# A change to a kernel

A Trainium2 kernel in raw Bass. Each change is traced through the code before it is run; then its result is given, and at the end why.

## The inputs

From the reference program:

~~~python
D_MODEL = 1024
BATCH = 1
SEQ = 256
DEPTH = 1
HEAD_DIM = 64
FOX_HEADS = D_MODEL // 2 // HEAD_DIM
RWKV_HEADS = D_MODEL // 2 // HEAD_DIM
FOX_WIDTH = FOX_HEADS * HEAD_DIM
RWKV_WIDTH = RWKV_HEADS * HEAD_DIM
D_MIX = FOX_WIDTH + RWKV_WIDTH
Q_BLOCK = 128
RMS_EPS = 1e-6
LNX_EPS = 64e-5
DECAY_LORA = max(32, int(round(1.8 * D_MODEL ** 0.5 / 32)) * 32)
ICLR_LORA = max(32, int(round(1.8 * D_MODEL ** 0.5 / 32)) * 32)
GATE_LORA = max(32, int(round(0.6 * D_MODEL ** 0.8 / 32)) * 32)
FOX_SPLITS = [FOX_WIDTH, FOX_WIDTH, FOX_WIDTH, FOX_WIDTH, FOX_HEADS, FOX_HEADS, FOX_HEADS]
RWKV_SPLITS = [RWKV_WIDTH, RWKV_WIDTH, RWKV_WIDTH, DECAY_LORA, ICLR_LORA, GATE_LORA]
FOX_COLS = sum(FOX_SPLITS)
RWKV_COLS = sum(RWKV_SPLITS)
D_IN_PROJ = FOX_COLS + RWKV_COLS
FORGET_BIAS_MEAN = 3.0
N_EXPERTS = 64
N_GROUPS = 8
TOPK_GROUPS = 4
TOP_K = 6
D_EXPERT = 256
D_SHARED = 256
ROUTED_SCALE = 2.5
EXPERT_BLOCK = 256
GROUP_HEADS = 4
N_GROUPS_2 = 4
N_IN = sum(IN_SIZES)
def setup_inputs(seed=0):
    out = dict(first_inputs(seed))
    for name, value in second_inputs(seed + 1).items():
        if name != "x":
            out[name + "_2"] = value
    return out
def setup_inputs(seed=0):
    import zlib
    import numpy as np
    out = dict(_drawn_inputs(seed))
    spreads = {}
    factors = {'fox_qn_g': 3.002,
     'fox_kn_g': 3.23,
     'rw_decay_up': 12.095,
     'mlstm_norm_2': 3.22,
     'hgrn_norm_2': 3.206,
     'ffn_conv_b_2': 8.0,
     'fox_on_g': 3.223,
     'rw_lnx_g': 3.026,
     'rw_lnx_b': 5.112}
    for name, (base, spread) in spreads.items():
        noise = np.random.default_rng([zlib.crc32(name.encode()), seed]).standard_normal(out[name].shape)
        drawn = base * np.exp(spread * noise) if base else spread * noise
        out[name] = jnp.asarray(drawn.astype(out[name].dtype))
    for name, factor in factors.items():
        out[name] = (out[name] * factor).astype(out[name].dtype)
    return out
~~~

## The kernel

This version passes the check below. Parts that the changes do not touch are left out, as marked.

~~~python
import math
from contextlib import ExitStack
import concourse.bass as bass
# ... lines 4 to 9 stand in the diff
P = 128
T = 2
D = 1024
KT = D // P
BANK = 512
# ... lines 15 to 18 left out
DECAY_R, ICLR_R, GATE_R = 64, 64, 160
RW_COLS = 3 * W1 + DECAY_R + ICLR_R + GATE_R
EXPERTS, GROUPS, TOP_GROUPS, TOP_K = 64, 8, 4, 6
# ... lines 22 to 27 stand in the diff
(M_Q, M_K, M_V, M_O) = (i * GW for i in range(4))
M_I, M_F = 4 * GW, 4 * GW + GH
(C_B, C_C, C_H, A_Q, A_K, A_V, H_Q, H_F, H_I, H_G) = (4 * GW + 2 * GH + i * GW for i in range(10))
# ... lines 31 to 41 left out
def shape_constants():
    row = np.arange(P)[:, None]
# ... lines 44 to 51 left out
    strict, incl = f(row < col), f(row <= col)
    c["wkv_mask"] = f(np.concatenate([strict, incl, strict, incl], 1))
    lv = []
    for level in range(LEVELS):
        n = 1 << level
        lv.append(((row // (2 * n)) == (col // (2 * n))) & ((row // n) % 2 == 1) & ((col // n) % 2 == 0))
    c["level"] = f(np.concatenate(lv, 1))
# ... lines 59 to 64 stand in the diff
    c["tril_strict"] = f(row > col)
    lt, span = [], []
    for level in range(LEVELS):
        n = 1 << level
        lt.append(lv[level].T)
        same = (row // (2 * n)) == (col // (2 * n))
        up_r, up_c = (row // n) % 2 == 1, (col // n) % 2 == 1
# ... lines 72 to 97 left out
def build(nc, A, consts, out):
    def load_cols(name, lo, n):
        return A[name].rearrange("(k p) n -> p k n", p=P)[:, :, lo:lo + n]
    def bcast(ap1d):
        return bass.AP(ap1d.tensor, ap1d.offset, [[0, P], [1, ap1d.shape[-1]]])
# ... lines 103 to 108 stand in the diff
        RING = 2
        ring = sb("ring", [P, RING, KT * BANK + BANK])
        x = sb("x", [P, T, D])
        xn = sb("xn", [P, T, D])
        xT = sb("xT", [P, KT, T * P])
        mod = sb("mod", [P, 3, D])
        gain = sb("gain", [P, 2, D])
        small = sb("small", [P, 64])
        ones = sb("ones", [1, P])
        cst = {}
        for name in CONST_0:
            cst[name] = sb("c_" + name, list(consts[name].shape))
        tmp = sb("tmp", [P, D])
        silu_c = sb("silu_c", [P, KT, P])
        ones_pp = sb("ones_pp", [P, P])
        SH, SC, GT = range(3)
# ... lines 125 to 129 left out
        gate_up = sb("gate_up", [P, 2, BANK], rw_stack)
# ... lines 131 to 181 left out
        rel = sb("rel", [BUCKETS + 1, GH], p2_stack)
        for name in CONST_2:
            cst[name] = sb("c_" + name, list(consts[name].shape), p2_stack)
# ... lines 185 to 203 stand in the diff
        ms = sb("ms", [P, 28, T * GH], mix_stack)
        e_row = sb("e_row", [GH, 2, T * P], mix_stack)
        qT2 = sb("qT2", [P, 2, T * P], mix_stack)
# ... lines 207 to 239 left out
        bank = [ctx.enter_context(nc.psum_tensor(f"bank{i}", [P, BANK], F32)) for i in range(8)]
        w_full = [sem(f"w_full{i}") for i in range(RING)]
        w_used = sem("w_used")
# ... lines 243 to 246 left out
        sc_mm = sem("sc_mm")
        sc_evac = sem("sc_evac")
# ... lines 249 to 265 left out
        vec_chain = sem("vec_chain")
# ... lines 267 to 287 left out
        u_evac = sem("u_evac")
        state_ready = sem("state_ready")
        y_ready = sem("y_ready")
# ... lines 291 to 304 stand in the diff
        rel_made = sem("rel_made")
        rel_mm = sem("rel_mm")
        rel_copied = sem("rel_copied")
# ... lines 308 to 339 left out
        def job(kind, w, lo, n, kt=KT, bias=None):
            dst = lambda slot: ring[:, slot, 0:kt * n].rearrange("p (k n) -> p k n", k=kt)
# ... lines 342 to 348 left out
        for which, h in ADA_FIRST:
# ... lines 350 to 352 left out
        for lo, n in FOX_JOBS + RW_JOBS:
            job("in", "w_in", lo, n)
        for which, h in ADA_GATE:
            job("ada", "ada_w", which * D + h * BANK, BANK, bias="ada_b")
        for which, h in ADA_FIRST:
# ... lines 358 to 362 left out
        for lo in range(0, IN2, BANK):
# ... lines 364 to 369 left out
        for i in range(FF_JOBS):
            job("ffn", "w_ffn_in_2", i * 256, 256)
            dst = lambda slot, lo=0: ring[:, slot, 0:KT * BANK].rearrange("p (k n) -> p k n", k=KT)[:, :, lo:lo + 256]
# ... lines 373 to 390 left out
        J_IN2 = J_GATE2 + 2
# ... lines 392 to 398 left out
        def after(j, t=0):
# ... lines 400 to 406 left out
        SC_CUMF = 0
        SC_FOX = 1
        SC_LORA = SC_FOX + HEADS
# ... lines 410 to 416 stand in the diff
        SC_X = SC_HG + 3 * (LEVELS + 1)
        TP_H2 = TP_Y + 4
        TP_IN2 = TP_H2 + 4
# ... lines 420 to 429 left out
        def slot(h):
# ... lines 431 to 434 left out
        block = ctx.enter_context(nc.Block())
        @block.sync
        def _(sp):
            def stream(first, last):
                for j in range(first, last):
                    if j >= RING:
                        sp.wait_ge(w_used, j - RING + 1)
# ... lines 442 to 460 stand in the diff
            sp.wait_ge(store_done, 16)
        @block.scalar
        def _(act):
            chain = [0]
            def link(ins):
                chain[0] += 1
                ins.then_inc(act_chain, 1)
                act.wait_ge(act_chain, chain[0])
            rstd_n = [0]
            def rstd(dst, src):
                rstd_n[0] += 1
                act.wait_ge(inv_var, rstd_n[0])
                act.activation(dst, src, ACT.Sqrt).then_inc(rstd_done, 1)
            def lin_copy(j, t, dst):
                act.wait_ge(lin_mm, after(j, t))
                act.activation(dst, bank[outputs[(j, t)] % 2][:, 0:jobs[j][2]], ACT.Copy).then_inc(lin_evac, 1)
# ... lines 477 to 481 left out
            act.dma_start(small[:, 0:KT], A["c"]).then_inc(c_loaded, 16)
            act.dma_start(x[:, :, :], A["x"].rearrange("(t p) d -> p t d", p=P)).then_inc(x_loaded, 16)
            act.dma_start(gain[:, 0, :], bcast(A["norm1_g"])).then_inc(gain_loaded[0], 16)
            act.dma_start(gain[:, 1, :], bcast(A["norm2_g"])).then_inc(gain_loaded[1], 16)
            for name in CONST_0 + CONST_1:
                act.dma_start(cst[name][:, :], consts[name]).then_inc(const_loaded, 16)
            for i, name in enumerate(("fox_qn_g", "fox_kn_g", "fox_on_g")):
                act.dma_start(fxp[:, i, :], bcast(A[name])).then_inc(par_loaded, 16)
            act.dma_start(forget_b[:, :], bcast(A["fox_forget_b"])).then_inc(par_loaded, 16)
            act.dma_start(mu[:, :], bcast(A["rw_mu"])).then_inc(par_loaded, 16)
            for i, name in enumerate(("rw_w0", "rw_a0", "rw_k_k", "rw_k_a", "rw_r_k", "rw_lnx_g", "rw_lnx_b")):
                act.dma_start(rwp[:, i, :], bcast(A[name])).then_inc(par_loaded, 16)
            act.dma_start(lora_up[0:DECAY_R, :], A["rw_decay_up"]).then_inc(par_loaded, 16)
            act.dma_start(lora_up[DECAY_R:P, :], A["rw_iclr_up"]).then_inc(par_loaded, 16)
            act.dma_start(gate_up[:, 0, :], A["rw_gate_up"][0:P, :]).then_inc(par_loaded, 16)
            act.dma_start(gate_up[0:GATE_R - P, 1, :], A["rw_gate_up"][P:GATE_R, :]).then_inc(par_loaded, 16)
            act.wait_ge(c_loaded, 16)
            act.activation(small[:, KT:2 * KT], small[:, 0:KT], ACT.Silu).then_inc(silu_done, 1)
# ... lines 500 to 544 left out
            for t in range(T):
                act.wait_ge(sc_mm, SC_CUM + t + 1)
# ... lines 547 to 552 left out
            act.wait_ge(sc_mm, SC_CUM + 3)
            act.activation(ws[:, 2, 0:4], bank[6 + (SC_CUM + 2) % 2][:, 0:4], ACT.Exp).then_inc(rw_exp, 1)
            for t in range(T):
                act.wait_ge(u_mm, 3 * t + 1)
                act.activation(rhs_u[:, 0, :], bank[2][:, :], ACT.Copy).then_inc(u_evac, 1)
                act.wait_ge(u_mm, 3 * t + 2)
                act.activation(rhs_u[:, 1, :], bank[3][:, :], ACT.Copy).then_inc(u_evac, 1)
                act.wait_ge(u_mm, 3 * t + 3)
                act.activation(y_rw[:, t, :], bank[2][:, :], ACT.Copy).then_inc(u_evac, 1)
            rstd(ws[:, 1, :], ws[:, 0, :])
# ... lines 563 to 568 stand in the diff
            for i, name in enumerate(ROWS):
                act.dma_start(rows2[:, i, :], bcast(A[name])).then_inc(p2_loaded, 16)
            for i in range(3):
                act.dma_start(rows2[:, 3 + i, :], bcast(A["sconv_w_2"][i])).then_inc(p2_loaded, 16)
            act.dma_start(conv_w[:, :, :], A["ffn_conv_w_2"]).then_inc(p2_loaded, 16)
            act.dma_start(conv_b[:, :], A["ffn_conv_b_2"]).then_inc(p2_loaded, 16)
            act.wait_ge(rel_made, 1)
            act.dma_start(rel[0:BUCKETS, :], A["rel_bias_2"]).then_inc(p2_loaded, 16)
            for name in CONST_2:
                act.dma_start(cst[name][:, :], consts[name]).then_inc(p2_loaded, 16)
            rstd(small[:, 18:20], small[:, 16:18])
            act.wait_ge(x1_ready, 2)
            for h in range(2):
                lin_copy(J_GATE2 + h, 0, mod[:, GT, h * BANK:(h + 1) * BANK])
            act.wait_ge(xn_ready, 2)
            for i in range(2):
                act.dma_start(gain_of(i), bcast(A[GAINS[i]])).then_inc(p2_loaded, 16)
# ... lines 586 to 607 stand in the diff
                act.dma_start(hankel[:, h, :], bass.AP(row.tensor, row.offset, [list(row.ap[0]), [1, P], [1, 2 * P]]))\
                    .then_inc(rel_copied, 16)
            rstd(small[:, 18:20], small[:, 16:18])
            rstd(small[:, 18:20], small[:, 16:18])
            for j in range(N_IN2):
                lo, n = jobs[J_IN2 + j][1:3]
                for t in range(T):
                    lin_copy(J_IN2 + j, t, z2[:, t, lo:lo + n])
                if j == 2:
                    act.wait_ge(lin_evac, after(J_IN2 + j, 1))
# ... lines 618 to 621 left out
            act.wait_ge(lin_evac, after(J_IN2 + N_IN2 - 1, 1))
# ... lines 623 to 625 left out
            act.activation(z2[:, :, H_G:H_G + GW], z2[:, :, H_G:H_G + GW], ACT.Silu).then_inc(hg_act, 1)
# ... lines 627 to 651 left out
            for level in range(LEVELS + 1):
                n = SC_HG + 3 * level
                act.wait_ge(sc_mm, n + 1)
# ... lines 655 to 659 left out
            act.dma_start(mem[:, :, :], A["mem_2"].rearrange("(t p) d -> p t d", p=P)).then_inc(mem_loaded, 16)
# ... lines 661 to 682 left out
            for i in range(4):
                act.wait_ge(lin_mm, after(J_CO, i))
                act.activation(hbuf[:, i // 2, (i % 2) * BANK:(i % 2 + 1) * BANK],
                               bank[outputs[(J_CO, i)] % 2][:, :], ACT.Copy).then_inc(lin_evac, 1)
# ... lines 687 to 689 left out
            def ffn_silu(i):
# ... lines 691 to 693 left out
                act.activation(siluT[:, i % 2, :, :], convT[:, i % 2, :, :], ACT.Silu).then_inc(silu_ready, 1)
# ... lines 695 to 711 left out
        def _(pe):
            full = [0] * RING
# ... lines 714 to 742 left out
            def score_bank():
                n = sc_n[0]
                sc_n[0] += 1
                if n >= 2:
                    pe.wait_ge(sc_evac, n - 1)
                return bank[6 + n % 2]
# ... lines 749 to 762 left out
            xTk = lambda k, t: xT[:, k, t * P:(t + 1) * P]
# ... lines 764 to 823 left out
            mm.then_inc(sc_mm, 1)
            for t in range(T):
# ... lines 826 to 829 left out
                for h in range(HEADS):
# ... lines 831 to 836 left out
                    pe.matmul(b[:, 3 * P:4 * P], tt(KTT_), tt(RT_), start=True, stop=True).then_inc(sc_mm, 1)
                for g in range(2):
# ... lines 839 to 843 left out
                    mm.then_inc(sc_mm, 1)
# ... lines 845 to 879 left out
                for h in range(HEADS):
                    c = slice(h * HD, (h + 1) * HD)
                    mm = pe.matmul(bank[2][:, c], gram[:, slot(h), 2, :], V(h), start=(t == 0), stop=True,
                                   skip_group_check=True)
# ... lines 884 to 891 left out
                for h in range(HEADS):
                    c = slice(h * HD, (h + 1) * HD)
                    pe.matmul(bank[2][:, c], gram[:, slot(h), 1, :], rhs_u[:, 1, c], start=(t == 0), stop=False,
                              skip_group_check=True)
                    mm = pe.matmul(bank[2][:, c], gram[:, slot(h), 3, :], V(h), start=False, stop=True,
                                   skip_group_check=True)
                mm.then_inc(u_mm, 1)
                if t == 0:
# ... lines 900 to 905 left out
                    mm.then_inc(sc_mm, 1)
            pe.wait_ge(y_ready, 1)
            transpose_all(xn)
# ... lines 909 to 921 stand in the diff
                    mm = pe.matmul(b[:, t * EXPERTS:(t + 1) * EXPERTS], xTk(k, t), router_w[:, k, :],
                                   start=(k == 0), stop=(k == KT - 1))
# ... lines 924 to 973 stand in the diff
            pe.matmul(bank[2][0:GH, 0:3 * P], rel[:, :], cst["bucket"][:, :], start=True, stop=True).then_inc(rel_mm, 1)
            pe.wait_ge(xn_ready, 3)
            transpose_all(xn)
            pe.wait_ge(tp_evac, TP_IN2 + 4)
            for j in range(N_IN2):
                dense(J_IN2 + j, xTk, bias=True)
# ... lines 980 to 983 left out
            pe.matmul(b[:, GH:2 * GH], ones_pp[:, :], ms[:, 3, 0:GH], start=False, stop=True).then_inc(sc_mm, 1)
# ... lines 985 to 1002 left out
            def weights(h):
                pe.matmul(score_bank()[:, 0:2 * P], cst["neg_head"][:, h * P:(h + 1) * P], e_row[0:GH, 1, :],
                          start=True, stop=True).then_inc(sc_mm, 1)
                b = score_bank()
                pe.matmul(b[:, 0:2 * P], head_of(kT2, h, 0, P), head_of(qT2, h), start=True, stop=True)
                pe.matmul(b[:, 2 * P:3 * P], head_of(kT2, h, P, 2 * P), head_of(qT2, h, P, 2 * P),
                          start=True, stop=True).then_inc(sc_mm, 1)
# ... lines 1010 to 1027 left out
            def moba_scores(h):
# ... lines 1029 to 1032 left out
                pe.matmul(b[:, P:3 * P], cst["anti"][:, :], hankel[:, h, :], start=False, stop=True).then_inc(sc_mm, 1)
# ... lines 1034 to 1196 left out
            def link(ins):
                n[0] += 1
                ins.then_inc(pool_chain, 1)
                pool.wait_ge(pool_chain, n[0])
# ... lines 1201 to 1220 left out
        def _(dve):
            chain = [0]
            def link(ins):
                chain[0] += 1
                ins.then_inc(vec_chain, 1)
                dve.wait_ge(vec_chain, chain[0])
# ... lines 1227 to 1419 left out
            dve.sem_inc(sc_evac, 1)
# ... lines 1421 to 1423 left out
            for t in range(T):
# ... lines 1425 to 1427 left out
                for h in range(HEADS):
                    n = base + h
                    dve.wait_ge(sc_mm, n + 1)
                    dve.tensor_tensor(gram[:, slot(h), :, :], four(bank[6 + n % 2]),
                                      cst["wkv_mask"][:, :].rearrange("p (i c) -> p i c", i=4), ALU.mult)\
                        .then_inc(sc_evac, 1)
                for level in range(LEVELS):
                    for g in range(2):
                        hs = slice(4 * g, 4 * g + 4)
                        if level == 0:
                            n = base + HEADS + g
                            dve.wait_ge(sc_mm, n + 1)
                            link(dve.tensor_tensor(amat[:, hs, :], four(bank[6 + n % 2]), level_mask(0), ALU.mult))
                            dve.sem_inc(sc_evac, 1)
# ... lines 1442 to 1456 left out
                if t == 0:
                    n = base + HEADS + 2
                    dve.wait_ge(sc_mm, n + 1)
# ... lines 1460 to 1462 left out
                    dve.sem_inc(sc_evac, 1)
# ... lines 1464 to 1486 left out
            for j in range(2):
                for t in range(T):
# ... lines 1489 to 1491 left out
                    dve.tensor_tensor(tmp[:, 0:BANK], bank[o % 2][:, :], mod[:, GT, c], ALU.mult).then_inc(lin_evac, 1)
# ... lines 1493 to 1499 left out
            rsqrt_mean(small[:, 16:18], small[:, 16:18], D, RMS_EPS)
            dve.wait_ge(gain_loaded[1], 16)
            link(dve.scalar_tensor_tensor(mod[:, SC, :], mod[:, SC, :], 1.0, gain[:, 1, :], ALU.add, ALU.mult))
            for t in range(T):
                link(dve.scalar_tensor_tensor(xn[:, t, :], x[:, t, :], small[:, 18 + t:19 + t], mod[:, SC, :],
                                              ALU.mult, ALU.mult))
# ... lines 1506 to 1512 stand in the diff
            def top(values, n, k, mask):
                for t in range(T):
                    dve.max(best8[:, t, 0:8], values[:, t, 0:n])
# ... lines 1516 to 1535 left out
            for t in range(T):
# ... lines 1537 to 1540 left out
                link(dve.tensor_tensor(by_group(masked[:, t, :]), by_group(sel[:, t, :]), wide(gmask), ALU.mult))
                link(dve.tensor_tensor(by_group(masked[:, t, :]), by_group(masked[:, t, :]),
                                       wide(group[:, t, 0:GROUPS]), ALU.add))
            top(masked, EXPERTS, TOP_K, picked)
            for t in range(T):
                link(dve.tensor_tensor(wts[:, t, :], score[:, t, :], picked[:, t, :], ALU.mult))
# ... lines 1547 to 1565 stand in the diff
                link(dve.tensor_tensor(x[:, t, :], x[:, t, :], tmp[:, :], ALU.add))
            dve.sem_inc(x2_ready, 1)
            FINAL, MIX_PRE, MIX_POST, MEM, CROSS_PRE, CROSS_POST, FFN_PRE, FFN_POST = range(8)
            def norm_into(dst, src, g):
# ... lines 1570 to 1593 left out
            dve.wait_ge(lin_evac, after(J_IN2 + C_H // BANK + (C_H % BANK + GW > BANK), 1))
            link(dve.tensor_tensor(conv[:, 0, :, :], z2[:, :, C_C:C_C + GW], z2[:, :, C_H:C_H + GW], ALU.mult))
            dve.sem_inc(conv_prod, 1)
            dve.wait_ge(sc_mm, SC_G2 + 1)
            link(dve.tensor_copy(ms[:, 4, :], bank[6 + SC_G2 % 2][:, 0:T * GH]))
            dve.sem_inc(sc_evac, 1)
# ... lines 1600 to 1606 left out
            def pair_copy(dst):
                dve.tensor_copy(dst[:, :, :], next_tp()[:, :].rearrange("p (i c) -> p i c", i=2)).then_inc(tp_evac, 1)
# ... lines 1609 to 1637 left out
            for h in range(GH):
                n = SC_ML + 2 * h
                dve.wait_ge(sc_mm, n + 1)
# ... lines 1641 to 1645 left out
                dve.sem_inc(sc_evac, 1)
                dve.sem_inc(d_ready, 1)
                dve.wait_ge(sc_mm, n + 2)
# ... lines 1649 to 1722 left out
            for level in range(LEVELS + 1):
# ... lines 1724 to 1742 left out
                for parity in range(2):
# ... lines 1744 to 1746 left out
                    if level < LEVELS:
                        mask = cst["level_t"][:, level * P:(level + 1) * P].unsqueeze(1).broadcast_to([P, 4, P])
                        dst = a if level == 0 else tmp[:, 0:BANK].rearrange("p (i c) -> p i c", i=4)
# ... lines 1750 to 1840 left out
def kernel(**inputs):
# ... lines 1842 to 1844 left out
    arrays, A = {}, {}
    for name in INPUTS:
# ... lines 1847 to 1859 left out
        A[name] = nc.dram_tensor("in_" + name, a.shape, mybir.dt.from_np(a.dtype), kind="ExternalInput").ap()
    consts = {}
    for name, a in shape_constants().items():
        arrays["const_" + name] = a
        consts[name] = nc.dram_tensor("const_" + name, a.shape, F32, kind="ExternalInput").ap()
# ... lines 1865 to 1868 left out
~~~

## The check

Each version is built for the chip and then run in the instruction-level simulator with its race detector on. The run must end, and the outputs must be finite and agree with the reference within bounds. A version can fail by a data race, a semaphore race, a deadlock, NaN or inf, wrong values, a read of memory that it has not written, or a refusal by the build. The simulator fills memory that was never written with NaN and refuses most reads of bytes that still belong to an earlier tile.

## Change 1, to the kernel above

~~~diff
--- before.py
+++ after.py
@@ -4,6 +4,7 @@
 import numpy as np
 from concourse import mybir
 F32 = mybir.dt.float32
+I32 = mybir.dt.int32
 ALU = mybir.AluOpType
 ACT = mybir.ActivationFunctionType
 AX = mybir.AxisListType
@@ -22,6 +23,12 @@
 GROUP_SIZE = EXPERTS // GROUPS
 D_E = 256
 ROUTED_SCALE = 2.5
+CS = 64
+TH = [CS * i for i in range(T * P // CS)]
+MAX_CHUNKS = (T * P * TOP_K + EXPERTS * (CS - 1)) // CS
+MAX_QUADS = -(-MAX_CHUNKS // 4)
+NC = 4 * MAX_QUADS + 4
+UNMATCHED = 4096.0
 GH = 4
 GW = GH * HD
 IN2 = 14 * GW + 2 * GH
@@ -59,6 +66,8 @@
     half = f((row >= P // 2) & (np.arange(2)[None, :] == 0)) + f((row < P // 2) & (np.arange(2)[None, :] == 1))
     c["halves"] = half
     c["pairs"] = f((row // HD) == (col // HD))
+    idx = np.concatenate([np.arange(NC), TH, np.arange(1, CS + 1)])[None, :] + np.zeros((P, 1))
+    c["moe_idx"] = f(np.concatenate([idx, row], 1))
     c["anti"] = f(row + col == P - 1)
     causal_t = np.where(row <= col, 0.0, MASKED)
     c["causal_t"] = f(np.concatenate([causal_t, np.zeros((P, P)), causal_t], 1))
@@ -103,6 +112,8 @@
     ctx = ExitStack()
     def sb(name, shape, stack=ctx):
         return stack.enter_context(nc.sbuf_tensor(name, shape, F32))
+    def stack_i32(stack, name, shape):
+        return stack.enter_context(nc.sbuf_tensor(name, shape, I32))
     def sem(name):
         return ctx.enter_context(nc.semaphore(name))
     with ctx:
@@ -185,19 +196,45 @@
         rel_row = sb("rel_row", [GH, 3 * P], p2_stack)
         hankel = sb("hankel", [P, GH, 2 * P], p2_stack)
         moe_stack = ExitStack()
-        SLOTS = 2
         GU_W = KT * 2 * D_E
         DN_W = (D_E // P) * D
-        ew = sb("ew", [P, SLOTS, GU_W + DN_W], moe_stack)
-        router_w = sb("router_w", [P, KT, EXPERTS], moe_stack)
-        router_b = sb("router_b", [P, EXPERTS], moe_stack)
-        score = sb("score", [P, T, EXPERTS], moe_stack)
-        sel = sb("sel", [P, T, EXPERTS], moe_stack)
-        rt = sb("rt", [P, 6, T, EXPERTS], moe_stack)
-        wts = sb("wts", [P, T, EXPERTS], moe_stack)
-        silu_g = sb("silu_g", [P, T, D_E], moe_stack)
-        act_e = sb("act_e", [P, T, D_E], moe_stack)
-        act_eT = sb("act_eT", [P, T, D_E // P, P], moe_stack)
+        gu_odd = sb("gu_odd", [P, 2, GU_W], moe_stack)
+        dn = sb("dn", [P, 4, DN_W], moe_stack)
+        moe_idx = sb("moe_idx", list(consts["moe_idx"].shape), moe_stack)
+        chunk_no, thresholds = moe_idx[:, 0:NC], moe_idx[0:EXPERTS, NC:NC + len(TH)]
+        slot_no = moe_idx[:, NC + len(TH):NC + len(TH) + CS]
+        expert_no = moe_idx[0:EXPERTS, NC + len(TH) + CS:NC + len(TH) + CS + 1]
+        taken = [0]
+        def in_gu_odd(rows, *dims):
+            n = math.prod(dims)
+            a = gu_odd[0:rows, 1, taken[0]:taken[0] + n]
+            taken[0] += n
+            assert taken[0] <= GU_W
+            return a if len(dims) == 1 else a.rearrange(("p (a b) -> p a b", "p (a b c) -> p a b c")[len(dims) - 2],
+                                                        **dict(zip("ab", dims[:-1])))
+        router_w = in_gu_odd(P, KT, EXPERTS)
+        router_b = in_gu_odd(P, EXPERTS)
+        score = in_gu_odd(P, T, EXPERTS)
+        sel = in_gu_odd(P, T, EXPERTS)
+        rt = in_gu_odd(P, 6, T, EXPERTS)
+        wts = in_gu_odd(P, T, EXPERTS)
+        maskT = in_gu_odd(EXPERTS, T * P)
+        rankT = in_gu_odd(EXPERTS, T * P)
+        wtsT = in_gu_odd(EXPERTS, T * P)
+        of_chunk = in_gu_odd(EXPERTS, 2, NC)
+        rc = sb("rc", [P, 16], moe_stack)
+        place = sb("place", [P, T, NC], moe_stack)
+        weight = sb("weight", [P, T, NC], moe_stack)
+        expert_of = stack_i32(moe_stack, "expert_of", [1, NC])
+        quads_i = stack_i32(moe_stack, "quads_i", [1, 1])
+        hgT = xT[:, :, 0:P]
+        y_sb = mod[:, SC, :]
+        pick = mod[:, SH, 0:BANK].rearrange("p (b t c) -> p b t c", b=2, t=T)
+        putT = mod[:, SH, BANK:D].rearrange("p (b t c) -> p b t c", b=2, t=T)
+        silu_g = silu_c[:, 4:8, :].rearrange("p (t b) c -> p t (b c)", t=T)
+        act_e = tmp[:, 0:BANK].rearrange("p (t c) -> p t c", t=T)
+        act_eT = tmp[:, BANK:D].rearrange("p (t k c) -> p t k c", t=T, k=D_E // P)
+        put = silu_c[:, 0:4, :].rearrange("p (b t) c -> p b t c", b=2)
         moe_stack.close()
         mix_stack = ExitStack()
         z2 = sb("z2", [P, T, IN2], mix_stack)
@@ -291,14 +328,27 @@
         x1_ready = sem("x1_ready")
         router_loaded = sem("router_loaded")
         router_sig = sem("router_sig")
-        e_full = [sem(f"e_full{i}") for i in range(SLOTS)]
-        e_used = sem("e_used")
+        sh_full = sem("sh_full")
+        gu_full = [sem(f"gu_full{i}") for i in range(2)]
+        dn_full = [sem(f"dn_full{i}") for i in range(2)]
+        mixer_read = sem("mixer_read")
+        routed = sem("routed")
+        quads_ready = sem("quads_ready")
+        pick_ready = sem("pick_ready")
+        gather_mm = sem("gather_mm")
+        gather_copied = sem("gather_copied")
         gu_mm = sem("gu_mm")
         gate_act = sem("gate_act")
         act_made = sem("act_made")
         actT_mm = sem("actT_mm")
         actT_copied = sem("actT_copied")
         down_mm = sem("down_mm")
+        y_copied = sem("y_copied")
+        put_mm = sem("put_mm")
+        put_copied = sem("put_copied")
+        spread_mm = sem("spread_mm")
+        experts_added = sem("experts_added")
+        experts_copied = sem("experts_copied")
         x2_ready = sem("x2_ready")
         w_done = sem("w_done")
         p2_loaded = sem("p2_loaded")
@@ -410,7 +460,8 @@
         SC_CUM = SC_LORA + 6
         SC_GRAM = SC_CUM + 3
         SC_ROUTER = SC_GRAM + 21
-        SC_G2 = SC_ROUTER + 1
+        SC_ROUTE = SC_ROUTER + 1
+        SC_G2 = SC_ROUTE + 4
         SC_ML = SC_G2 + 1
         SC_MOBA = SC_ML + 2 * GH
         SC_HG = SC_MOBA + GH
@@ -442,19 +493,32 @@
                     for dst, src in jobs[j][4]:
                         sp.dma_start(dst(j % RING), src).then_inc(w_full[j % RING], 16)
             stream(0, J_IN2)
-            def expert(slot, gate_w, up_w, down_w):
-                dst = ew[:, slot, 0:GU_W].rearrange("p (k n) -> p k n", k=KT)
-                sp.dma_start(dst[:, :, 0:D_E], gate_w.rearrange("(k p) n -> p k n", p=P)).then_inc(e_full[slot], 16)
-                sp.dma_start(dst[:, :, D_E:2 * D_E], up_w.rearrange("(k p) n -> p k n", p=P)).then_inc(e_full[slot], 16)
-                sp.dma_start(ew[:, slot, GU_W:].rearrange("p (k n) -> p k n", k=D_E // P),
-                             down_w.rearrange("(k p) n -> p k n", p=P)).then_inc(e_full[slot], 16)
-            sp.wait_ge(e_used, 1)
-            expert(0, A["sh_w_gate"], A["sh_w_up"], A["sh_w_down"])
-            with sp.Fori(0, EXPERTS // SLOTS) as i:
-                for k in range(SLOTS):
-                    e = i * SLOTS + k
-                    sp.wait_ge(e_used, e + 1)
-                    expert((k + 1) % SLOTS, A["exp_w_gate"][e], A["exp_w_up"][e], A["exp_w_down"][e])
+            def gate_up(dst, gate_w, up_w, full):
+                dst = dst.rearrange("p (k n) -> p k n", k=KT)
+                sp.dma_start(dst[:, :, 0:D_E], gate_w.rearrange("(k p) n -> p k n", p=P)).then_inc(full, 16)
+                sp.dma_start(dst[:, :, D_E:2 * D_E], up_w.rearrange("(k p) n -> p k n", p=P)).then_inc(full, 16)
+            def down(dst, down_w, full):
+                sp.dma_start(dst.rearrange("p (k n) -> p k n", k=D_E // P),
+                             down_w.rearrange("(k p) n -> p k n", p=P)).then_inc(full, 16)
+            sp.wait_ge(mixer_read, 1)
+            gate_up(gu_odd[:, 0, :], A["sh_w_gate"], A["sh_w_up"], sh_full)
+            down(dn[:, 2, :], A["sh_w_down"], sh_full)
+            sp.wait_ge(quads_ready, 1)
+            sp.wait_ge(w_used, J_IN2)
+            quads = sp.value_load(quads_i[0:1, 0:1], min_val=1, max_val=MAX_QUADS)
+            with sp.Fori(0, quads) as i:
+                for parity in range(2):
+                    p = i * 2 + parity
+                    e = [sp.value_load(expert_of[0:1, bass.ds(i * 4 + 2 * parity + c, 1)], min_val=0,
+                                       max_val=EXPERTS - 1) for c in range(2)]
+                    sp.wait_ge(gu_mm, p + 1)
+                    for c in range(2):
+                        gate_up(ring[:, c, 0:GU_W] if parity == 0 else gu_odd[:, c, :],
+                                A["exp_w_gate"][e[c]], A["exp_w_up"][e[c]], gu_full[parity])
+                    sp.wait_ge(spread_mm, p + 2)
+                    for c in range(2):
+                        down(dn[:, 2 * parity + c, :], A["exp_w_down"][e[c]], dn_full[parity])
+            sp.wait_ge(experts_copied, 1)
             stream(J_IN2, len(jobs))
             sp.wait_ge(out_ready, 1)
             sp.dma_start(out.rearrange("(t p) d -> p t d", p=P), x[:, :, :]).then_inc(store_done, 16)
@@ -563,6 +627,7 @@
             act.wait_ge(y_ready, 1)
             act.dma_start(router_w[:, :, :], A["router_w"].rearrange("(k p) n -> p k n", p=P)).then_inc(router_loaded, 16)
             act.dma_start(router_b[:, :], bcast(A["router_bias"])).then_inc(router_loaded, 16)
+            act.dma_start(moe_idx[:, :], consts["moe_idx"]).then_inc(router_loaded, 16)
             for i, name in enumerate(GAINS):
                 if i >= 2:
                     act.dma_start(gain_of(i), bcast(A[name])).then_inc(p2_loaded, 16)
@@ -586,22 +651,43 @@
             act.wait_ge(sc_mm, SC_ROUTER + 1)
             act.activation(score[:, :, :], bank[6 + SC_ROUTER % 2][:, 0:T * EXPERTS].rearrange("p (t e) -> p t e", t=T),
                            ACT.Sigmoid).then_inc(router_sig, 1)
-            def expert_gate(u, t):
-                act.wait_ge(gu_mm, u * T + t + 1)
+            for t in range(T):
+                act.wait_ge(gu_mm, t + 1)
                 act.activation(silu_g[:, t, :], bank[4 + t][:, 0:D_E], ACT.Silu).then_inc(gate_act, 1)
-            def expert_actT(u, t):
-                act.wait_ge(actT_mm, u * T + t + 1)
+            for t in range(T):
+                act.wait_ge(actT_mm, t + 1)
                 act.activation(act_eT[:, t, :, :], bank[6 + t][:, 0:D_E].rearrange("p (k c) -> p k c", c=P),
                                ACT.Copy).then_inc(actT_copied, 1)
-            expert_gate(0, 0)
-            expert_gate(0, 1)
-            expert_actT(0, 0)
-            with act.Fori(0, EXPERTS) as e:
-                expert_actT(e, 1)
-                expert_gate(e + 1, 0)
-                expert_gate(e + 1, 1)
-                expert_actT(e + 1, 0)
-            expert_actT(EXPERTS, 1)
+            def gathered(p):
+                act.wait_ge(gu_mm, p + 2)
+                for h in range(2):
+                    act.wait_ge(gather_mm, p * 2 + h + 1)
+                    act.activation(hgT[:, 4 * h:4 * h + 4, :], bank[6 + h][:, :].rearrange("p (k c) -> p k c", c=P),
+                                   ACT.Copy).then_inc(gather_copied, 1)
+            def put_copy(p, parity):
+                act.wait_ge(put_mm, p + 1)
+                act.activation(putT[:, parity, :, :], bank[5][:, 2 * P:4 * P].rearrange("p (t c) -> p t c", t=T),
+                               ACT.Copy).then_inc(put_copied, 1)
+            gathered(0)
+            put_copy(0, 0)
+            act.wait_ge(quads_ready, 1)
+            quads = act.value_load(quads_i[0:1, 0:1], min_val=1, max_val=MAX_QUADS)
+            with act.Fori(0, quads) as i:
+                for parity in range(2):
+                    p = i * 2 + parity
+                    act.wait_ge(gu_mm, p + 3)
+                    act.activation(silu_g[:, 0, :], bank[4][:, 0:D_E], ACT.Silu).then_inc(gate_act, 1)
+                    gathered(p + 1)
+                    act.wait_ge(actT_mm, p + 3)
+                    act.activation(act_eT[:, 0, :, :], bank[5][:, 0:D_E].rearrange("p (k c) -> p k c", c=P),
+                                   ACT.Copy).then_inc(actT_copied, 1)
+                    act.wait_ge(spread_mm, p + 3)
+                    for h in range(2):
+                        act.wait_ge(down_mm, p * 2 + 1 + h)
+                        act.activation(y_sb[:, h * BANK:(h + 1) * BANK], bank[6 + h][:, :], ACT.Copy)\
+                            .then_inc(y_copied, 1)
+                    put_copy(p + 1, 1 - parity)
+            act.sem_inc(experts_copied, 1)
             act.wait_ge(hankel_made, 1)
             for h in range(GH):
                 row = rel_row[h:h + 1, :]
@@ -909,13 +995,13 @@
             pe.wait_ge(tp_evac, TP_Y + 4)
             for j in range(2):
                 dense(J_OUT + j, xTk)
-            pe.sem_inc(e_used, 1)
+            pe.sem_inc(mixer_read, 1)
             for j in range(2):
                 dense(J_GATE2 + j, cb, 1, True)
             pe.wait_ge(xn_ready, 2)
             transpose_all(xn)
             pe.wait_ge(tp_evac, TP_H2 + 4)
-            pe.wait_ge(router_loaded, 32)
+            pe.wait_ge(router_loaded, 48)
             b = score_bank()
             for t in range(T):
                 for k in range(KT):
@@ -924,50 +1010,114 @@
             mm.then_inc(sc_mm, 1)
             pe.wait_ge(lin_evac, after(J_GATE2 + 1))
             pe.wait_ge(sc_evac, SC_ROUTER + 1)
-            def gate_up_half(u, t, slot, half):
-                for k in range(half * KT // 2, (half + 1) * KT // 2):
-                    mm = pe.matmul(bank[4 + t][:, :], xTk(k, t), ew[:, slot, k * BANK:(k + 1) * BANK],
+            pe.wait_ge(sh_full, 48)
+            for t in range(T):
+                for k in range(KT):
+                    mm = pe.matmul(bank[4 + t][:, :], xTk(k, t), gu_odd[:, 0, k * BANK:(k + 1) * BANK],
                                    start=(k == 0), stop=(k == KT - 1))
-                if half:
-                    mm.then_inc(gu_mm, 1)
-            def act_transpose(u, t):
-                pe.wait_ge(act_made, u * T + t + 1)
+                mm.then_inc(gu_mm, 1)
+            mask = rt[:, 2, :, :]
+            pe.wait_ge(routed, 1)
+            b = score_bank()
+            for t in range(T):
+                pe.matmul(b[0:EXPERTS, t * P:(t + 1) * P], mask[:, t, :], cst["ident"][:, :], start=True, stop=True)
+            pe.matmul(b[0:EXPERTS, 2 * P:3 * P], mask[:, 0, :], cst["triu"][:, :], start=True, stop=True)
+            pe.matmul(b[0:EXPERTS, 3 * P:4 * P], mask[:, 1, :], cst["triu"][:, :], start=True, stop=False)
+            pe.matmul(b[0:EXPERTS, 3 * P:4 * P], mask[:, 0, :], ones_pp[:, :], start=False, stop=True).then_inc(sc_mm, 1)
+            b = score_bank()
+            for t in range(T):
+                mm = pe.transpose(b[0:EXPERTS, t * P:(t + 1) * P], wts[:, t, :], cst["ident"][:, :])
+            mm.then_inc(sc_mm, 1)
+            pe.wait_ge(routed, 2)
+            b = score_bank()
+            pe.matmul(b[0:EXPERTS, 0:1], cst["triu"][0:EXPERTS, 0:EXPERTS], rc[0:EXPERTS, 0:1], start=True, stop=True)
+            pe.matmul(b[:, 1:2], ones_pp[0:EXPERTS, :], rc[0:EXPERTS, 0:1], start=True, stop=True).then_inc(sc_mm, 1)
+            pe.wait_ge(routed, 3)
+            b = score_bank()
+            for t in range(T):
+                tok = slice(t * P, (t + 1) * P)
+                c = slice(t * NC, (t + 1) * NC)
+                pe.matmul(b[:, c], rankT[:, tok], of_chunk[:, 0, :], start=True, stop=False)
+                pe.matmul(b[:, c], ones_pp[0:EXPERTS, :], of_chunk[:, 1, :], start=False, stop=True)
+                c = slice((2 + t) * NC, (3 + t) * NC)
+                pe.matmul(b[:, c], wtsT[:, tok], of_chunk[:, 0, :], start=True, stop=True)
+            pe.matmul(b[0:1, 4 * NC:5 * NC], expert_no, of_chunk[:, 0, :], start=True, stop=True).then_inc(sc_mm, 1)
+            pe.wait_ge(sc_evac, SC_ROUTE + 4)
+            for t in range(T):
+                pe.wait_ge(act_made, t + 1)
                 for i in range(D_E // P):
                     mm = pe.transpose(bank[6 + t][:, i * P:(i + 1) * P], act_e[:, t, i * P:(i + 1) * P],
                                       cst["ident"][:, :])
                 mm.then_inc(actT_mm, 1)
-            def down(u, t, slot, first=False, last=False):
-                pe.wait_ge(actT_copied, u * T + t + 1)
+            for t in range(T):
+                pe.wait_ge(actT_copied, t + 1)
                 for h in range(2):
                     for k in range(D_E // P):
-                        lo = GU_W + k * D + h * BANK
-                        mm = pe.matmul(bank[2 * t + h][:, :], act_eT[:, t, k, :], ew[:, slot, lo:lo + BANK],
-                                       start=(first and k == 0), stop=(last and k == D_E // P - 1),
+                        lo = k * D + h * BANK
+                        mm = pe.matmul(bank[2 * t + h][:, :], act_eT[:, t, k, :], dn[:, 2, lo:lo + BANK],
+                                       start=(k == 0), stop=False, skip_group_check=True)
+                mm.then_inc(spread_mm, 1)
+            CHUNKS = (slice(0, CS), slice(CS, 2 * CS))
+            def gather(p, parity):
+                pe.wait_ge(pick_ready, p + 1)
+                pe.wait_ge(y_copied, p * 2 + 2)
+                for k in range(KT):
+                    for t in range(T):
+                        mm = pe.matmul(bank[6 + k // 4][:, k % 4 * P:(k % 4 + 1) * P], xn[:, t, k * P:(k + 1) * P],
+                                       pick[:, parity, t, :], start=(t == 0), stop=(t == T - 1))
+                    if k % 4 == 3:
+                        mm.then_inc(gather_mm, 1)
+            def put_transpose(p, parity):
+                pe.wait_ge(actT_copied, p + 2)
+                for t in range(T):
+                    mm = pe.transpose(bank[5][:, (2 + t) * P:(3 + t) * P], put[:, parity, t, :], cst["ident"][:, :])
+                mm.then_inc(put_mm, 1)
+            def spread(p, parity, last=False):
+                pe.wait_ge(y_copied, p * 2 + 4)
+                pe.wait_ge(put_copied, p + 1)
+                for t in range(T):
+                    for h in range(2):
+                        mm = pe.matmul(bank[2 * t + h][:, :], putT[:, 1 - parity, t, :],
+                                       y_sb[:, h * BANK:(h + 1) * BANK], start=False, stop=last,
                                        skip_group_check=True)
-                mm.then_inc(down_mm, 1)
-                if t == T - 1:
-                    pe.wait_ge(down_mm, u * T + t + 1)
-                    pe.sem_inc(e_used, 1)
-            def expert_unit(u, slot, full, first=False, previous_first=False):
-                pe.wait_ge(e_full[slot], full)
-                gate_up_half(u, 0, slot, 0)
-                if not first:
-                    act_transpose(u - 1, 1)
-                gate_up_half(u, 0, slot, 1)
-                if not first:
-                    down(u - 1, 1, (slot + 1) % SLOTS, first=previous_first)
-                gate_up_half(u, 1, slot, 0)
-                act_transpose(u, 0)
-                gate_up_half(u, 1, slot, 1)
-                down(u, 0, slot, first=first)
-            expert_unit(0, 0, 48, first=True)
-            expert_unit(1, 1, 48, previous_first=True)
-            expert_unit(2, 0, 96)
-            with pe.Fori(1, EXPERTS // SLOTS) as i:
-                expert_unit(i * SLOTS + 1, 1, i * 48 + 48)
-                expert_unit(i * SLOTS + 2, 0, i * 48 + 96)
-            act_transpose(EXPERTS, 1)
-            down(EXPERTS, 1, 0, last=True)
+                return mm
+            gather(0, 0)
+            put_transpose(0, 0)
+            quads = pe.value_load(quads_i[0:1, 0:1], min_val=1, max_val=MAX_QUADS)
+            with pe.Fori(0, quads) as i:
+                for parity in range(2):
+                    p = i * 2 + parity
+                    gu_w = (lambda c: ring[:, c, 0:GU_W]) if parity == 0 else (lambda c: gu_odd[:, c, :])
+                    pe.wait_ge(gather_copied, p * 2 + 2)
+                    pe.wait_ge(act_made, p + 2)
+                    pe.wait_ge(gu_full[parity], i * 64 + 64)
+                    for k in range(KT):
+                        for c in range(2):
+                            mm = pe.matmul(bank[4][CHUNKS[c], :], hgT[:, k, CHUNKS[c]],
+                                           gu_w(c)[:, k * BANK:(k + 1) * BANK], start=(k == 0), stop=(k == KT - 1))
+                    mm.then_inc(gu_mm, 1)
+                    gather(p + 1, 1 - parity)
+                    pe.wait_ge(put_copied, p + 1)
+                    pe.wait_ge(act_made, p + 3)
+                    for k in range(D_E // P):
+                        mm = pe.transpose(bank[5][:, k * P:(k + 1) * P], act_e[:, 0, k * P:(k + 1) * P],
+                                          cst["ident"][:, :])
+                    mm.then_inc(actT_mm, 1)
+                    spread(p, parity).then_inc(spread_mm, 1)
+                    pe.wait_ge(dn_full[parity], i * 32 + 32)
+                    pe.wait_ge(actT_copied, p + 3)
+                    for h in range(2):
+                        pe.wait_ge(gather_copied, p * 2 + 3 + h)
+                        for k in range(D_E // P):
+                            for c in range(2):
+                                lo = k * D + h * BANK
+                                mm = pe.matmul(bank[6 + h][CHUNKS[c], :], act_eT[:, 0, k, CHUNKS[c]],
+                                               dn[:, 2 * parity + c, lo:lo + BANK], start=(k == 0),
+                                               stop=(k == D_E // P - 1))
+                        mm.then_inc(down_mm, 1)
+                    put_transpose(p + 1, 1 - parity)
+            spread(quads * 2, 0, last=True).then_inc(experts_added, 1)
+            pe.wait_ge(experts_copied, 1)
             pe.wait_ge(p2_loaded, 16 * N_P2)
             pe.wait_ge(router_sig, 1)
             pe.wait_ge(x2_ready, 1)
@@ -1506,7 +1656,7 @@
                 link(dve.tensor_tensor(xn[:, t, :], xn[:, t, :], mod[:, SH, :], ALU.add))
             dve.sem_inc(xn_ready, 1)
             untranspose()
-            dve.wait_ge(router_loaded, 32)
+            dve.wait_ge(router_loaded, 48)
             dve.wait_ge(router_sig, 1)
             dve.sem_inc(sc_evac, 1)
             best8, group, picked, eq, cum, masked = (rt[:, i, :, :] for i in range(6))
@@ -1547,19 +1697,76 @@
                 link(dve.tensor_reduce(best8[:, t, 9:10], wts[:, t, :], AX.X, ALU.add))
                 link(dve.reciprocal(best8[:, t, 9:10], best8[:, t, 9:10]))
                 link(dve.tensor_scalar(wts[:, t, :], wts[:, t, :], best8[:, t, 9:10], ROUTED_SCALE, ALU.mult, ALU.mult))
-            def expert_act(u, t, weight, first=False):
-                dve.wait_ge(gate_act, u * T + t + 1)
-                if not first:
-                    dve.wait_ge(actT_mm, (u - 1) * T + t + 1)
-                dve.scalar_tensor_tensor(act_e[:, t, :], silu_g[:, t, :], weight, bank[4 + t][:, D_E:2 * D_E],
-                                         ALU.mult, ALU.mult).then_inc(act_made, 1)
-            for t in range(T):
-                expert_act(0, t, 1.0, first=True)
-            with dve.Fori(0, EXPERTS) as e:
-                for t in range(T):
-                    expert_act(e + 1, t, wts[:, t, bass.ds(e, 1)])
-            for t in range(T):
-                dve.wait_ge(down_mm, EXPERTS * T + t + 1)
+            dve.sem_inc(routed, 1)
+            for t in range(T):
+                dve.wait_ge(gate_act, t + 1)
+                dve.tensor_tensor(act_e[:, t, :], silu_g[:, t, :], bank[4 + t][:, D_E:2 * D_E], ALU.mult)\
+                    .then_inc(act_made, 1)
+            n = SC_ROUTE
+            dve.wait_ge(sc_mm, n + 1)
+            ranks = bank[6 + n % 2]
+            link(dve.tensor_copy(maskT[:, :], ranks[0:EXPERTS, 0:T * P]))
+            link(dve.tensor_scalar(rc[0:EXPERTS, 4:4 + len(TH)], thresholds, ranks[0:EXPERTS, 4 * P - 1:4 * P], None,
+                                   ALU.is_lt))
+            link(dve.tensor_reduce(rc[0:EXPERTS, 0:1], rc[0:EXPERTS, 4:4 + len(TH)], AX.X, ALU.add))
+            dve.sem_inc(routed, 1)
+            link(dve.scalar_tensor_tensor(rankT[:, :], ranks[0:EXPERTS, T * P:2 * T * P], UNMATCHED, maskT[:, :],
+                                          ALU.add, ALU.mult))
+            link(dve.tensor_scalar(rankT[:, :], rankT[:, :], -UNMATCHED, None, ALU.add))
+            dve.sem_inc(sc_evac, 1)
+            dve.wait_ge(sc_mm, n + 2)
+            link(dve.tensor_copy(wtsT[:, :], bank[6 + (n + 1) % 2][0:EXPERTS, 0:T * P]))
+            dve.sem_inc(sc_evac, 1)
+            dve.wait_ge(sc_mm, n + 3)
+            link(dve.tensor_copy(rc[0:EXPERTS, 2:3], bank[6 + (n + 2) % 2][0:EXPERTS, 0:1]))
+            link(dve.tensor_copy(rc[:, 3:4], bank[6 + (n + 2) % 2][:, 1:2]))
+            dve.sem_inc(sc_evac, 1)
+            link(dve.tensor_tensor(rc[0:EXPERTS, 1:2], rc[0:EXPERTS, 2:3], rc[0:EXPERTS, 0:1], ALU.subtract))
+            mine, minus = of_chunk[:, 0, :], of_chunk[:, 1, :]
+            link(dve.tensor_scalar(mine, chunk_no[0:EXPERTS, :], rc[0:EXPERTS, 1:2], None, ALU.is_ge))
+            link(dve.scalar_tensor_tensor(mine, chunk_no[0:EXPERTS, :], rc[0:EXPERTS, 2:3], mine, ALU.is_lt, ALU.mult))
+            link(dve.scalar_tensor_tensor(minus, chunk_no[0:EXPERTS, :], rc[0:EXPERTS, 1:2], mine, ALU.subtract,
+                                          ALU.mult))
+            link(dve.tensor_scalar(minus, minus, -float(CS), None, ALU.mult))
+            dve.sem_inc(routed, 1)
+            first_of_quad = chunk_no[:, 0:NC].rearrange("p (q c) -> p q c", c=4)[:, :, 0]
+            link(dve.tensor_scalar(mod[:, SC, 0:NC // 4], first_of_quad, rc[:, 3:4], None, ALU.is_lt))
+            link(dve.tensor_reduce(rc[:, 8:9], mod[:, SC, 0:NC // 4], AX.X, ALU.add))
+            link(dve.tensor_copy(quads_i[:, :], rc[0:1, 8:9]))
+            dve.wait_ge(sc_mm, n + 4)
+            tables = bank[6 + (n + 3) % 2]
+            link(dve.tensor_copy(expert_of[:, :], tables[0:1, 4 * NC:5 * NC]))
+            link(dve.tensor_copy(place[:, :, :], tables[:, 0:2 * NC].rearrange("p (t c) -> p t c", t=T)))
+            link(dve.tensor_copy(weight[:, :, :], tables[:, 2 * NC:4 * NC].rearrange("p (t c) -> p t c", t=T)))
+            dve.sem_inc(sc_evac, 1)
+            dve.sem_inc(quads_ready, 1)
+            def make_pick(p, parity):
+                for t in range(T):
+                    for c in range(2):
+                        at_chunk = bass.ds(p * 2 + c, 1)
+                        dve.tensor_scalar(pick[:, parity, t, c * CS:(c + 1) * CS], slot_no, place[:, t, at_chunk],
+                                          None, ALU.is_equal)
+                        dve.tensor_scalar(put[:, parity, t, c * CS:(c + 1) * CS], slot_no, place[:, t, at_chunk],
+                                          weight[:, t, at_chunk], ALU.is_equal, ALU.mult)
+                link(dve.drain())
+                dve.sem_inc(pick_ready, 1)
+            link(dve.memset(y_sb, 0.0))
+            link(dve.memset(putT[:, 1, :, :], 0.0))
+            dve.sem_inc(y_copied, 4)
+            make_pick(0, 0)
+            make_pick(1, 1)
+            quads = dve.value_load(quads_i[0:1, 0:1], min_val=1, max_val=MAX_QUADS)
+            with dve.Fori(0, quads) as i:
+                for parity in range(2):
+                    p = i * 2 + parity
+                    dve.wait_ge(gate_act, p + 3)
+                    dve.wait_ge(actT_mm, p + 2)
+                    dve.tensor_tensor(act_e[:, 0, :], silu_g[:, 0, :], bank[4][:, D_E:2 * D_E], ALU.mult)\
+                        .then_inc(act_made, 1)
+                    dve.wait_ge(put_mm, p + 1)
+                    make_pick(p + 2, parity)
+            dve.wait_ge(experts_added, 1)
+            for t in range(T):
                 for h in range(2):
                     c = slice(h * BANK, (h + 1) * BANK)
                     link(dve.tensor_tensor(tmp[:, c], bank[2 * t + h][:, :], mod[:, GT, c], ALU.mult))
~~~

### Trace

1. The diff, in order.
- I32 is added. New constants: CS=64, TH=[0,64,128,192], MAX_CHUNKS=(1536+4032)//64=87, MAX_QUADS=22, NC=92.
- Constant `moe_idx` is [128, 92+4+64+1=161]; an int32 allocator is added.
- moe_stack: `ew` gives way to `gu_odd`, `dn`, `moe_idx`, `rc`, `place`, `weight`, two int tiles, and views into gu_odd slot 1, xT, mod, silu_c and tmp.
- Semaphores: e_full/e_used go, about 17 arrive. SC_G2 moves by 4.
- SP: shared load, then a runtime quad loop into ring, gu_odd and dn. ACT: third router DMA, new gate/gather/y/put copies.
- PE: routing matmuls on banks 6/7, then gather, gate (bank 4), transposes (bank 5), down (6/7), spread (0..3). DVE: tables, picks, activation.

2. Views. GU_W=4096. `taken` runs 512, 576, 704, 832, 1600, 1728, 1984, 2240, 2496, 2680, so the assert holds. pick and putT take 512 columns each of mod SH. put takes silu_c rows 0..3, silu_g rows 4..7. The stack grows from 15552 to 17022 floats. The overall total cannot be formed, since other tiles are left out.

3. Score banks. Adding 4 keeps the parity of every later SC index. Does a routing group overwrite an unread bank? Group n+2 needs sc_evac >= SC_ROUTE+1, which DVE raises after its last read of `ranks`; group n+3 needs SC_ROUTE+2, after the wtsT copy. Each accumulation pair is issued adjacently, so no other start clears its written bits between them. 5*92=460 columns fit a bank.

4. Table arithmetic. Inclusive counts end in column 4P-1; the number of thresholds below the count is ceil(count/64). triu gives last-exclusive chunk `rc[:,2]`, and subtraction gives the first. `(rank+4096)*mask-4096` leaves rank 1..256 or -4096. For a matching chunk, place = rank-64*(c-first), compared with 1..64. An unowned chunk has place 0, which matches no slot, and expert 0. The quad count is the number of q with 4q < total: 1..22. The values are small integers, exact in fp32. A PSUM pointer scalar or a single PSUM tensor input appears per DVE instruction, so the Trainium skill's two-PSUM-input warning in "PSUM — Partial Sum Buffer" is not met.

5. First writers. thresholds, slot_no and expert_no come from the third DMA; both PE and DVE now wait for 48. cst["triu"] has its declaration in left-out lines; nothing printed decides against it. The tables in gu_odd slot 1 are overwritten by SP only for p=1, after `quads_ready`, itself after sc_mm n+4, the last PE read. Slot 0 (shared weights) is overwritten at p=1 too, with `gu_mm` >= 2, both shared halves done. That closes.

6. Weight ring. gu_mm is 2 after shared, p+3 after pair p. SP for p waits p+1: p=2 needs 3, pair 0 done; p=43 needs 44, pair 41 done. Four DMAs give 64 per quad, matching `i * 64 + 64`. dn: spread_mm is 2 after shared, p+3 after spread(p). SP waits p+2: p=1 needs 3, so shared use of slot 2 is over; p=2 needs 4, spread(1), issued after down(0). The tensor-engine page says matmuls complete in program order, so down(0) is complete. Two DMAs give 32. No in-flight DMA of the next quad can fill an earlier count, since PE's wait precedes the work SP waits on.

7. Does SP deadlock with PE? For pair p SP issues the gate weights before waiting for spread(p-1); PE needs dn only after spread(p). Pair 0 finds spread_mm=2. No cycle.

8. Banks 6/7. gather(p+1) waits y_copied >= 2p+4. DVE seeds 4 and ACT adds 2 per pair, so 2p+4 means pair p-1 copied. down(p), half h, waits gather_copied >= 2p+3+h; gathered(0) gave 2 and pair p+1 reaches 2p+4. Could ACT's increment race with DVE's 4? ACT's first y copy needs down_mm 1, behind PE's wait on y_copied >= 4, which only the seed can supply. Ordered.

9. Bank 5. Transpose of act_e at p waits put_copied >= p+1 (initial 1, plus one per pair). put_transpose(p+1) waits actT_copied >= p+3 (shared 2, then p+3). ACT is off the bank each time. Bank 4: PE waits act_made >= p+2, and DVE had waited for gate_act, so both readers are through. The shared t=1 half in bank 5 is read before actT_copied reaches 2.

10. Reused SBUF. hgT for p+1 is written after gu_mm >= p+3: pair p has read it; gathered(0) waits 2, so shared has read xT. y_sb is rewritten after spread_mm >= p+3, which is spread(p), reader of y(p-1). The same wait covers putT[1-parity]. act_eT is rewritten after actT_mm p+3, issued behind down(p-1). act_e waits actT_mm >= p+2, pair p-1 transposed. pick/put for p+2 wait put_mm >= p+1, after gather(p) on PE. make_pick's eight instructions end in a linked `dve.drain()` before pick_ready; a drain waits for idle according to the skill. Is silu_c still live when ACT writes silu_g? gu_mm >= 1 follows the GATE2 dense jobs on PE.

11. Partial outputs. Chunks use partitions 0:64 and 64:128, distinct quadrants, so interleaved starts on bank 4 and 6/7 do not clear each other. Banks 0..3 are started once by shared k=0, and no other matmul writes them before the last spread, so start=False accumulates. spread(0) adds memset zeros times zeros.

12. Ends. With quads=22, make_pick reaches p=45, chunk 91 < 92. ACT puts 45 copies; spread(44) needs put_copied 45, y_copied 92=4+88, and uses putT[:,1], the odd last pair. experts_added is met; DVE then reads banks 0..3, and `x2_ready` still precedes the rel matmul on bank 2. SP resumes the ring on experts_copied, after ACT has seen the last gu_mm.

13. Registers. quads_i is read by SP and ACT after quads_ready; PE is behind pick_ready, incremented later by DVE; DVE linked its own copy. expert_of is written before quads_ready.

14. Nothing found fails. The riskiest access is SP's p=1 write over the routing tables, closed by `sp.wait_ge(quads_ready, 1)`. What remains is space, const placement and hidden reuse of mod or silu_c. The forecast is a pass.

Verdict before the run: it passes the check (chance of passing: 77 in 100).

### Result

The version failed with a data race.

~~~text
RaceCondition: Single-core race (core 0)
READ(tmp) without proper synchronization with prior op WRITE(tmp) which is DVE instruction #728, but this READ is only synchronized with DVE instructions through #727.
Prior Instruction I-4805 : DVE TensorTensor wait:S[experts_added]>=1 out=[dt.float32@tmp_set:[[1024, 128], [1, 512]]] in=[dt.float32@bank0_set:[[512, 128], [1, 512]], dt.float32@mod_set+2048:[[3072, 128], [1, 512]]] op=AluOpType.mult  update:S[vec_chain]++1
Current Instruction I-4809 : DVE TensorTensor wait:S[vec_chain]>=256 out=[dt.float32@x_set:[[2048, 128], [1, 1024]]] in=[dt.float32@x_set:[[2048, 128], [1, 1024]], dt.float32@tmp_set:[[1024, 128], [1, 1024]]] op=AluOpType.add  update:S[vec_chain]++1
~~~

## Trying a fix

The message says that DVE I-4809 reads tmp after waiting for vec_chain>=256, which does not order it after I-4805, the bank0 product written to tmp and counted on vec_chain. `link` takes its target from the Python counter `chain[0]`. `make_pick` calls `link(dve.drain())` twice in the body of `dve.Fori(0, quads)`. Building counts 2, while the run adds 2*quads. With more than one quad, every later link target is too low and the first two after the loop are already met, so the x addition is not held. Inside the loop, on later passes the linked wait is likewise already met, though the drain itself still stands before `dve.sem_inc(pick_ready, 1)`. The repair here keeps run-time increments off `vec_chain` and publishes the picks at drain completion. Putting pick_ready on the drain does both; other printed runtime loops contain no link.

~~~diff
--- before.py
+++ after.py
@@ -1749,6 +1749,5 @@
                         dve.tensor_scalar(put[:, parity, t, c * CS:(c + 1) * CS], slot_no, place[:, t, at_chunk],
                                           weight[:, t, at_chunk], ALU.is_equal, ALU.mult)
-                link(dve.drain())
-                dve.sem_inc(pick_ready, 1)
+                dve.drain().then_inc(pick_ready, 1)
             link(dve.memset(y_sb, 0.0))
             link(dve.memset(putT[:, 1, :, :], 0.0))
~~~

vec_chain now receives only increments counted at build time, so the target before I-4809 covers both products. pick_ready still rises once per pair, when the drain behind the eight pick and put writes completes. Reuse of pick and put remains behind put_mm. The small new risk is how the detector orders drain increments with no wait between them. The larger risk is wrong values or hidden tile reuse after the routed experts, which the first race stopped from showing. Chance of passing: 84 in 100.

The patched version passed the check.

The run confirms that the race is gone with the drain off `vec_chain` and `pick_ready` raised by the drain itself; it does not show, as the patched version was not run on a chip, what a chip does. The patch cures the fault: pick_ready still rises once per pair and the drain stays. It gives up no part of the change. The printed runtime loops show no other link to mend; for the left-out lines only the passing run speaks.

## Why change 1 failed

The rule comes from the code of `link`: a target that `link` counts when the kernel is built, one for each increment written, matches the semaphore only if each increment written is also executed once. Before the change the DVE loop raised only `act_made`, with targets that followed the trip, so the later linked `tmp` writes and the add were ordered.

A chip could be harmed. From the second trip the drain's wait is already met, though the drain itself still stands before `dve.sem_inc(pick_ready, 1)`. After the loop, the second `tmp` write directly precedes the add, and the Trainium skill (VectorE) measured stale tails when a copy reads what the instruction before it wrote, without a semaphore; one intervening instruction removes that for the first `tmp` write. The failing version was not run on a chip.

The trace in hindsight. Step 10 is the incomplete one: "make_pick's eight instructions end in a linked `dve.drain()` before pick_ready; a drain waits for idle". It assumed that the linked wait holds on every trip and never expanded `link`. The printed `chain[0] += 1` beside `with dve.Fori(0, quads)` shows the gap. For quads=2 the loop adds 4 to `vec_chain` and 2 to the counter, so each later wait is 2 too low.

Step 12 then let "DVE then reads banks 0..3" pass without testing the linked `tmp` writes and the add behind the loop. Step 14 named the SP write over the tables as the riskiest access, which is ordered. The counts recomputed in steps 2, 3, 6, 8, 9 and 12 hold. The trace named no fault.

To carry over. When a helper that counts its semaphore target in Python is called inside a runtime loop, compare the increments that all the trips execute with what its counter gained when the loop was built, then check every later wait on that semaphore, inside and after the loop.
